# A change to a kernel

A Trainium2 kernel in Tile for eight cores. Each change is traced through the code before it is run; then its result is given, and at the end why.

## The reference

~~~python
import math
import jax, jax.numpy as jnp
from jax import lax
import numpy as np
D_MODEL = 4096
BATCH = 1
SEQ = 256
DEPTH = 1
CHUNK = 64
Q_BLOCK = 128
HEAD_DIM = 128
ATTN_WIDTH = D_MODEL // 2
ATTN_HEADS = ATTN_WIDTH // HEAD_DIM
RNN_WIDTH = D_MODEL // 2
RNN_BLOCKS = 16
RNN_BLOCK_DIM = RNN_WIDTH // RNN_BLOCKS
CONV_W = 4
RG_C = 8.0
N_BRANCH = 2
EPS = 1e-6
IN_SPLITS = (ATTN_WIDTH, ATTN_WIDTH, ATTN_WIDTH, ATTN_WIDTH, ATTN_HEADS, RNN_WIDTH, RNN_WIDTH)
IN_COLS = sum(IN_SPLITS)
kernel_name = "hybrid_fox_rglru_gated_merge"
def _rms(xf, eps=EPS):
    return xf * lax.rsqrt(jnp.mean(jnp.square(xf), axis=-1, keepdims=True) + eps)
def _split_cols(p):
    idx = np.cumsum(IN_SPLITS)[:-1].tolist()
    return jnp.split(p, idx, axis=-1)
def _forgetting_attention(q, k, v, log_f):
    B, H, S, Dh = q.shape
    n_blocks = S // Q_BLOCK
    scale = 1.0 / math.sqrt(Dh)
    F = jnp.cumsum(log_f, axis=-1)
    k_pos = jnp.arange(S)
    def block(i):
        start = i * Q_BLOCK
        q_blk = lax.dynamic_slice_in_dim(q, start, Q_BLOCK, axis=2)
        F_q = lax.dynamic_slice_in_dim(F, start, Q_BLOCK, axis=2)
        s = jnp.einsum('bhqd,bhkd->bhqk', q_blk, k) * scale
        s = s + (F_q[..., :, None] - F[..., None, :])
        q_pos = start + jnp.arange(Q_BLOCK)
        mask = q_pos[:, None] >= k_pos[None, :]
        s = jnp.where(mask, s, jnp.float32(-1e30))
        p = jax.nn.softmax(s, axis=-1)
        return jnp.einsum('bhqk,bhkd->bhqd', p, v)
    out = lax.map(block, jnp.arange(n_blocks))
    out = jnp.transpose(out, (1, 2, 0, 3, 4)).reshape(B, H, S, Dh)
    return out
def _causal_depthwise_conv(x, w, b):
    S = x.shape[1]
    xp = jnp.pad(x, ((0, 0), (CONV_W - 1, 0), (0, 0)))
    out = b
    for tap in range(CONV_W):
        out = out + xp[:, tap:tap + S, :] * w[tap]
    return out
def _rg_lru(xr, w_rg_a, b_rg_a, w_rg_x, b_rg_x, lru_lambda):
    B, S, W = xr.shape
    xb = xr.reshape(B, S, RNN_BLOCKS, RNN_BLOCK_DIM)
    r = jax.nn.sigmoid(jnp.einsum('bsnd,nde->bsne', xb, w_rg_a).reshape(B, S, W) + b_rg_a)
    i = jax.nn.sigmoid(jnp.einsum('bsnd,nde->bsne', xb, w_rg_x).reshape(B, S, W) + b_rg_x)
    log_a = -RG_C * r * jax.nn.softplus(-lru_lambda)
    a = jnp.exp(log_a)
    mult = jnp.sqrt(-jnp.expm1(2.0 * log_a))
    bx = mult * (i * xr)
    def combine(left, right):
        a_l, b_l = left
        a_r, b_r = right
        return a_l * a_r, a_r * b_l + b_r
    _, h = lax.associative_scan(combine, (a, bx), axis=1)
    return h
def setup_float32(seed: int = 0) -> dict:
    key = jax.random.key(0)
    ks = jax.random.split(key, 24)
    D = D_MODEL
    f32 = jnp.float32
    nrm = lambda k, shape, s: jax.random.normal(k, shape, f32) * s
    x = nrm(ks[0], (BATCH, SEQ, D), 1.0)
    c = nrm(ks[1], (BATCH, D), 1.0)
    w_ada = nrm(ks[2], (D, 3 * D), 0.5 * D ** -0.5)
    b_ada = nrm(ks[3], (3 * D,), 0.02)
    norm_w = 1.0 + nrm(ks[4], (D,), 0.02)
    w_in = nrm(ks[5], (D, IN_COLS), D ** -0.5)
    b_f = 3.0 + nrm(ks[6], (ATTN_HEADS,), 0.5)
    q_norm_w = 1.0 + nrm(ks[7], (HEAD_DIM,), 0.02)
    k_norm_w = 1.0 + nrm(ks[8], (HEAD_DIM,), 0.02)
    conv_w = nrm(ks[9], (CONV_W, RNN_WIDTH), CONV_W ** -0.5)
    conv_b = nrm(ks[10], (RNN_WIDTH,), 0.02)
    w_rg_a = nrm(ks[11], (RNN_BLOCKS, RNN_BLOCK_DIM, RNN_BLOCK_DIM), RNN_BLOCK_DIM ** -0.5)
    b_rg_a = nrm(ks[12], (RNN_WIDTH,), 0.02)
    w_rg_x = nrm(ks[13], (RNN_BLOCKS, RNN_BLOCK_DIM, RNN_BLOCK_DIM), RNN_BLOCK_DIM ** -0.5)
    b_rg_x = nrm(ks[14], (RNN_WIDTH,), 0.02)
    a_base = jax.random.uniform(ks[15], (RNN_WIDTH,), f32, 0.9, 0.999)
    sig_l = a_base ** (1.0 / RG_C)
    lru_lambda = jnp.log(sig_l) - jnp.log1p(-sig_l)
    w_br_attn = nrm(ks[16], (ATTN_WIDTH, D), ATTN_WIDTH ** -0.5)
    w_br_rnn = nrm(ks[17], (RNN_WIDTH, D), RNN_WIDTH ** -0.5)
    w_gate = nrm(ks[18], (D, N_BRANCH * D), D ** -0.5)
    b_gate = nrm(ks[19], (N_BRANCH * D,), 0.02)
    w_out = nrm(ks[20], (D, D), D ** -0.5)
    return {"x": x, "c": c, "w_ada": w_ada, "b_ada": b_ada, "norm_w": norm_w,
            "w_in": w_in, "b_f": b_f, "q_norm_w": q_norm_w, "k_norm_w": k_norm_w,
            "conv_w": conv_w, "conv_b": conv_b, "w_rg_a": w_rg_a, "b_rg_a": b_rg_a,
            "w_rg_x": w_rg_x, "b_rg_x": b_rg_x, "lru_lambda": lru_lambda,
            "w_br_attn": w_br_attn, "w_br_rnn": w_br_rnn, "w_gate": w_gate,
            "b_gate": b_gate, "w_out": w_out}
def reference_float32(x, c, w_ada, b_ada, norm_w, w_in, b_f, q_norm_w, k_norm_w, conv_w, conv_b,
              w_rg_a, b_rg_a, w_rg_x, b_rg_x, lru_lambda, w_br_attn, w_br_rnn, w_gate,
              b_gate, w_out):
    dt = x.dtype
    f32 = jnp.float32
    B, S, D = x.shape
    mod = jnp.dot(jax.nn.silu(c.astype(f32)), w_ada.astype(f32)) + b_ada.astype(f32)
    shift, scale, gate_res = jnp.split(mod, 3, axis=-1)
    for _layer in range(DEPTH):
        h = _rms(x.astype(f32)) * norm_w.astype(f32)
        h = (h * (1.0 + scale[:, None, :]) + shift[:, None, :]).astype(dt)
        proj = jnp.einsum('bsd,de->bse', h, w_in)
        q, k, v, z_a, f_logit, x_r, z_r = _split_cols(proj)
        def heads(t):
            return t.reshape(B, S, ATTN_HEADS, HEAD_DIM).transpose(0, 2, 1, 3).astype(f32)
        qh = _rms(heads(q)) * q_norm_w.astype(f32)
        kh = _rms(heads(k)) * k_norm_w.astype(f32)
        vh = heads(v)
        log_f = jax.nn.log_sigmoid(f_logit.astype(f32) + b_f.astype(f32))
        log_f = jnp.transpose(log_f, (0, 2, 1))
        att = _forgetting_attention(qh, kh, vh, log_f)
        att = att.transpose(0, 2, 1, 3).reshape(B, S, ATTN_WIDTH)
        y_a = (att * jax.nn.silu(z_a.astype(f32))).astype(dt)
        y_a = jnp.einsum('bsw,wd->bsd', y_a, w_br_attn)
        xc = _causal_depthwise_conv(x_r.astype(f32), conv_w.astype(f32), conv_b.astype(f32))
        hr = _rg_lru(xc, w_rg_a.astype(f32), b_rg_a.astype(f32), w_rg_x.astype(f32),
                     b_rg_x.astype(f32), lru_lambda.astype(f32))
        y_r = (hr * jax.nn.silu(z_r.astype(f32))).astype(dt)
        y_r = jnp.einsum('bsw,wd->bsd', y_r, w_br_rnn)
        g = jax.nn.sigmoid(jnp.einsum('bsd,de->bse', h, w_gate).astype(f32) + b_gate.astype(f32))
        g_a, g_r = jnp.split(g, N_BRANCH, axis=-1)
        merged = (g_a * y_a.astype(f32) + g_r * y_r.astype(f32)).astype(dt)
        out = jnp.einsum('bsd,de->bse', merged, w_out)
        x = (x.astype(f32) + gate_res[:, None, :] * out.astype(f32)).astype(dt)
    return x
_drawn_inputs = setup_float32
def setup_float32(seed=0):
    import zlib
    import numpy as np
    out = dict(_drawn_inputs(seed))
    spreads = {}
    factors = {'b_ada': 3.884,
     'norm_w': 8.0,
     'b_f': 6.715,
     'q_norm_w': 8.0,
     'k_norm_w': 8.0,
     'conv_b': 6.569,
     'w_rg_a': 2.871,
     'b_rg_a': 64.0,
     'b_rg_x': 41.322,
     'b_gate': 21.846}
    for name, (base, spread) in spreads.items():
        noise = np.random.default_rng([zlib.crc32(name.encode()), seed]).standard_normal(out[name].shape)
        drawn = base * np.exp(spread * noise) if base else spread * noise
        out[name] = __import__('jax').numpy.asarray(drawn.astype(out[name].dtype))
    for name, factor in factors.items():
        out[name] = (out[name] * factor).astype(out[name].dtype)
    return out
def setup_inputs():
    return {k: jnp.asarray(v).astype(jnp.bfloat16) for k, v in setup_float32(0).items()}
def reference(**inputs):
    out = reference_float32(**{k: v.astype(jnp.float32) for k, v in inputs.items()})
    return jax.tree.map(lambda v: v.astype(jnp.bfloat16), out)
~~~

## The kernel

This version passes the check below. Parts that the changes do not touch are left out, as marked.

~~~python
import math
from concourse import bass, mybir
from concourse.libnrt import PhysicalAddress, logical_to_physical_core_id
AF = mybir.ActivationFunctionType
ALU = mybir.AluOpType
AX = mybir.AxisListType
ET = mybir.EngineType
BF = mybir.dt.bfloat16
F32 = mybir.dt.float32
C8 = ("core_a", "core_b", "hbm")
EPS = 1e-6
GROUPS = [list(range(8))]
# ... lines 13 to 17 left out
        "conv_b": (C8,),
        "w_rg_a": (C8, None, None),
        "b_rg_a": (C8,),
        "w_rg_x": (C8, None, None),
        "b_rg_x": (C8,),
        "lru_lambda": (C8,),
        "w_br_attn": (None, C8),
        "w_br_rnn": (None, C8),
        "w_out": (None, C8),
    }
R_BM, R_NW, R_C, N1 = 0, 64, 96, 128
# ... lines 29 to 35 stand in the diff
        logical_to_physical_core_id(base + r, arm.node_id_4 & 1, trn_type="TRN2") for r in range(8)
    ]
def remote_dst(ap, phys, sem):
    pa = PhysicalAddress.from_phys(phys)
    return bass.Dst(ap, rid=pa.rid, pnc=pa.pnc, write_sem=sem.sem)
def all_gather(tc, cc, sem, src, slot):
    for arm in tc.SwitchCoreId([ET.Pool], n=256):
        rank, cores = chip_cores(arm)
        me = arm.pa.phys
        near = [p for p in cores if p % 8 // 4 == me % 8 // 4]
        far = [p for p in cores if p % 8 // 4 != me % 8 // 4]
        cc.remote_dma_fused([
            bass.RemoteDMATransfer(dma_engine_mask=mask, src=src, dsts=[remote_dst(slot(rank), p, sem) for p in ps])
            for mask, ps in ((NEAR_MASK, near), (FAR_MASK, far))
        ])
def gather_to_first(tc, cc, sem, src, slot, acquire):
    for arm in tc.SwitchCoreId([ET.Pool], n=256):
        rank, cores = chip_cores(arm)
        same = cores[0] % 8 // 4 == arm.pa.phys % 8 // 4
        if rank:
            cc.remote_dma_fused([
                bass.RemoteDMATransfer(dma_engine_mask=0xFFFF if same else FAR_MASK, src=src,
                                       dsts=[remote_dst(slot(rank), cores[0], sem)])
            ])
        else:
            cc.wait_entry_barrier(synchronizes=acquire)
            cc.wait_inc(sem, 3 * 16 + 4 * 8, acquire=acquire)
class Stream:
    def __init__(self, tc, pool, nc, items):
        self.tc, self.pool, self.nc, self.items = tc, pool, nc, items
        self.tiles = {}
        self.pos = 0
        self.last = []
    def fill(self, limit=None):
# ... lines 70 to 76 stand in the diff
                d = self.nc.sync.dma_start(out=dst(v), in_=src, allow_slow_non_contiguous=True)
                self.throttle(d)
                names.append(d)
            self.last.append(names[0])
            self.tiles[key] = v
    def throttle(self, d):
        if len(self.last) >= DEPTH:
            self.tc.add_manual_dep(
                d.ins, self.last[-DEPTH].ins.name,
                mybir.DependencyInfo(mybir.DependencyClass.Sync, mybir.DependencyReason.DATA),
                reason="loads in flight")
    def get(self, key):
        return self.tiles[key]
    def done(self, key):
        del self.tiles[key]
        self.fill()
def kernel(tc, ins, outs):
    nc = tc.nc
    ins = {k: v[tuple(slice(None) for _ in v.shape)] for k, v in ins.items()}
    out = outs[0][:, :, :]
    x = ins["x"]
    w_ada, w_in, w_gate = ins["w_ada"], ins["w_in"], ins["w_gate"]
    b_ada, b_gate = ins["b_ada"], ins["b_gate"]
    with (
        tc.sbuf_pool(name="const", bufs=1) as cp,
        tc.sbuf_pool(name="big", bufs=1) as bigp,
        tc.sbuf_pool(name="tmp", bufs=3) as tp,
        tc.sbuf_pool(name="wts", bufs=WBUFS) as wp,
        tc.psum_pool(name="psum", bufs=1) as pp,
    ):
        ctx = tc.manual_schedule(engines=None)
        ctx.__enter__()
        pid = nc.sync.partition_id()
        def bank(i, dtype=F32):
            return pp.tile([128, 512 if dtype == F32 else 1024], dtype, name=f"b{i}", tag=f"b{i}")
        def mm(o, l, r, start, stop):
            nc.tensor.matmul(o, l, r, start=start, stop=stop, skip_group_check=True)
        rows0 = cp.tile([16, 128], BF, name="rows0")
        rows1 = cp.tile([N1, 128], BF, name="rows1")
# ... lines 116 to 142 stand in the diff
        ld(rows1, R_C, 32, c_flat, nc.gpsimd)
        onesf = cp.tile([128, 128], F32, name="onesf")
        nc.vector.memset(onesf[:], 1.0)
        def flat(k, c):
            return lambda t: t[:, 0:k * c].rearrange("p (k c) -> p k c", k=k)
        whole = lambda v: v
        items = []
        ada_rows = w_ada[bass.ds(pid % 2 * 2048, 2048), :]
        def ada(P):
            col = pid // 4 * 4096 + pid // 2 % 2 * 256 + P * 512
            for g in range(2):
                src = ada_rows[g * 1024:(g + 1) * 1024, bass.ds(col, 256)].rearrange("(k p) c -> p k c", p=128)
                items.append((("m", P, g), flat(8, 256), [(whole, src)]))
        def inB(P):
            src = w_in[P * 512:(P + 1) * 512, :].rearrange("(k p) c -> p k c", p=128)
            items.append((("B", P), lambda t: t[:, 0:2048].rearrange("p (k s c) -> p k s c", s=2, k=4), [
                ((lambda v, s=s: v[:, :, s]), src[:, :, bass.ds(pid * 256 + 8208 + s * 2048, 256)])
                for s in range(2)]))
# ... lines 161 to 184 stand in the diff
        for eh in range(2):
            for nm in ("w_br_rnn", "w_br_attn"):
                for g in range(2):
                    src = ins[nm][g * 1024:(g + 1) * 1024, eh * 256:(eh + 1) * 256].rearrange(
                        "(k p) c -> p k c", p=128)
                    items.append(((nm, eh, g), flat(8, 256), [(whole, src)]))
        for e in range(4):
            v = ins["w_out"].rearrange("(r e p) c -> e p r c", r=8, e=4, p=128)
            for g in range(2):
# ... lines 194 to 201 stand in the diff
        lnh = cp.tile([128, 1], F32, name="lnh")
        nc.vector.memset(lnh[:], math.log(0.5))
        xpad = cp.tile([128, 2, 260], F32, name="xpad")
        nc.vector.memset(xpad[:, :, 0:3], 0.0)
        def silu_c(dst, src):
            nc.scalar.activation(dst, src, AF.Exp, scale=-1.0)
            nc.vector.tensor_scalar(dst, dst, 1e30, 1.0, ALU.min, ALU.add)
            nc.vector.reciprocal(dst, dst)
            nc.vector.tensor_mul(dst, dst, src)
        mps = bank(7)
        def modulation(P, *gs):
            for g in gs or range(2):
                w = W.get(("m", P, g))
                for k in range(8):
                    kc = g * 8 + k
                    for e in range(2):
                        mm(mps[:, 2 * P + e:2 * P + e + 1], w[:, k, e * 128:(e + 1) * 128], cs[:, kc:kc + 1],
                           P == 0 and kc == 0 and e == 0, kc == 15)
                W.done(("m", P, g))
            if g == 0:
                return
            mine = cp.tile([128, 2], F32, name=f"mine{P}")
# ... lines 224 to 241 stand in the diff
        nc.vector.tensor_copy(ch[:], t0[:, 0:16])
        csh = cp.tile([128, 16], F32, name="csh")
        silu_c(csh[:], ch[:])
        cs = cp.tile([128, 16], BF, name="cs")
        nc.vector.tensor_copy(cs[:], csh[:])
        ss = cp.tile([128, 2], F32, name="ss")
        for h in range(2):
            sq = tp.tile([128, 512], BF, name="sq", tag="sq")
            if h:
                nc.vector.scalar_tensor_tensor(sq[:], xres[:, h, :], 1.0, xres[:, h, :], ALU.mult, ALU.mult,
                                               accum_out=ss[:, h:h + 1])
            else:
# ... lines 254 to 271 stand in the diff
        nc.scalar.activation(rstd[:], rstd[:], AF.Exp, scale=-0.5)
        rdiag = cp.tile([128, 256], F32, name="rdiag")
        for h in range(2):
            nc.vector.tensor_scalar(rdiag[:, h * 128:(h + 1) * 128], ident[:], rstd[:, h:h + 1], None, ALU.mult)
        rps_b = bank(4)
        mm(rps_b[:, 0:256], onesf[:], rdiag[:], True, True)
        warm_up(5)
        rstd_b = cp.tile([128, 256], F32, name="rstd_b")
        hT = bigp.tile([128, 32, 256], BF, name="hT", tag="S2")
        def modulate(P):
            rb = rstd_b[:] if P else rps_b[:, 0:256]
            es = cp.tile([128, 4, 2], F32, name=f"es{P}")
            nc.vector.tensor_add(es[:], ev[P][:, :, 0, :], ev[P][:, :, 1, :])
            ef = es[:].rearrange("p (t u) e -> p t (u e)", t=2)
            nc.vector.tensor_add(ef, ef, vec1[:, R_BM:R_BM + 64].rearrange("p (t k) -> p t k", t=2)[
                :, :, 4 * P:4 * P + 4])
            sh = es[:, 0:2, :].rearrange("p u e -> p (u e)")
            am = cp.tile([128, 4], F32, name=f"am{P}")
            nc.vector.scalar_tensor_tensor(am[:], es[:, 2:4, :].rearrange("p u e -> p (u e)"), 1.0,
                                           vec1[:, R_NW + 4 * P:R_NW + 4 * P + 4], ALU.add, ALU.mult)
# ... lines 292 to 298 stand in the diff
        mask = cp.tile([128, 128], BF, name="mask")
        nc.gpsimd.memset(mask[:], 0.0)
        nc.gpsimd.affine_select(out=mask[:], in_=mask[:], pattern=[[-1, 128]], compare_op=ALU.is_ge,
                                fill=-1e30, base=0, channel_multiplier=1)
        tri = cp.tile([128, 256], BF, name="tri")
        nc.gpsimd.memset(tri[:], 1.0)
        nc.gpsimd.affine_select(out=tri[:], in_=tri[:], pattern=[[1, 256]], compare_op=ALU.is_ge,
                                fill=0.0, base=0, channel_multiplier=-1)
        onesb = cp.tile([128, 128], BF, name="onesb")
        nc.vector.memset(onesb[:], 1.0)
        pid_g = nc.gpsimd.partition_id()
        bf_row = cp.tile([1, 2], BF, name="bf_row")
        bgr_row = cp.tile([1, 512], BF, name="bgr_row")
        wrg = cp.tile([128, 4, 128], BF, name="wrg")
        csf = cp.tile([128, 32], F32, name="csf")
        def small_loads():
            g = nc.gpsimd
            ld(rows2, R_GA, 4, b_gate[bass.ds(pid_g * 512, 512)], g)
            ld(rows2, R_GB, 4, b_gate[bass.ds(pid_g * 512 + 4096, 512)], g)
# ... lines 318 to 322 left out
            ld(rows2, R_LM, 2, ins["lru_lambda"], g)
            ld(rows2, R_QN, 1, ins["q_norm_w"], g)
            ld(rows2, R_KN, 1, ins["k_norm_w"], g)
            yield
            g.dma_start(out=bf_row[:], in_=ins["b_f"][None, :])
            g.dma_start(out=bgr_row[:], in_=b_ada[bass.ds(pid_g * 512 + 8192, 512)][None, :])
            yield
            g.dma_start(out=wrg[:, 0:2, :], in_=ins["w_rg_a"].rearrange("n d e -> d n e"))
            g.dma_start(out=wrg[:, 2:4, :], in_=ins["w_rg_x"].rearrange("n d e -> d n e"))
            yield
# ... lines 333 to 339 stand in the diff
                for k in range(4):
                    kc = 4 * P + k
                    for e in range(2):
                        mm(acc[nm][:, e * 256:(e + 1) * 256], w[:, k, s, e * 128:(e + 1) * 128], hT[:, kc, :],
                           kc == 0 and e == 0, kc == 31)
            W.done(("B", P))
        def proj_A(P, *hfs):
            for hf in hfs or range(2):
                w = W.get(("A", P, hf))
                for k in range(2):
                    kc = 4 * P + hf * 2 + k
                    for s, nm in ((1, "k"), (0, "q"), (3, "za")):
                        for e in range(2):
# ... lines 353 to 359 stand in the diff
        sp4 = cp.tile([128, 2], F32, name="sp4")
# ... lines 361 to 373 stand in the diff
            if P == 5:
                mm(mps[:, 64:64 + N2], rows2[:], ident[0:N2, 0:N2], False, True)
                nc.vector.tensor_copy(vec[:], mps[:, 64:64 + N2])
                nc.vector.tensor_scalar(hv[:], vec[:], 0.5, None, ALU.mult)
                lam = vec[:, R_LM:R_LM + 2]
                nc.scalar.activation(spt[:], lam, AF.Abs)
                nc.scalar.activation(spt[:], spt[:], AF.Exp, scale=-1.0)
                nc.scalar.activation(spt[:], spt[:], AF.Ln, bias=1.0)
                nc.vector.tensor_scalar(sp4[:], lam, -1.0, 0.0, ALU.mult, ALU.max)
                nc.vector.tensor_add(sp4[:], sp4[:], spt[:])
                nc.vector.tensor_scalar(sp4[:], sp4[:], 4.0, None, ALU.mult)
                nc.vector.tensor_scalar(nsp4[:], sp4[:], -1.0, None, ALU.mult)
                nc.vector.tensor_scalar(qw[:], vec[:, R_QN:R_QN + 1], 1.0 / math.sqrt(128.0), None, ALU.mult)
            proj_B(P)
            if P == 7:
# ... lines 389 to 395 stand in the diff
        def silu2(i, nm):
            nc.scalar.activation(sz[:, i, :], acc[nm][:], AF.Tanh, scale=0.5)
            nc.vector.scalar_tensor_tensor(sz[:, i, :], sz[:, i, :], 1.0, acc[nm][:], ALU.add, ALU.mult)
        nc.scalar.copy(xpad[:, :, 3:259], acc["xr"][:].rearrange("p (n s) -> p n s", n=2))
        nc.scalar.preload_act_table_set("exp_and_others")
        for n in range(2):
            nc.vector.tensor_scalar(xc[:, n, :], xpad[:, n, 3:259], vec[:, R_CW + 6 + n:R_CW + 7 + n],
                                    vec[:, R_CB + n:R_CB + n + 1], ALU.mult, ALU.add)
        for t in (2, 1, 0):
            for n in range(2):
                nc.vector.scalar_tensor_tensor(xc[:, n, :], xpad[:, n, t:t + 256],
                                               vec[:, R_CW + 2 * t + n:R_CW + 2 * t + n + 1], xc[:, n, :],
                                               ALU.mult, ALU.add)
        nc.vector.tensor_copy(xcb[:], xc[:])
# ... lines 410 to 457 stand in the diff
                nc.scalar.activation(tr[:, gi, n, :], rps[gi][:, n * 256:(n + 1) * 256], AF.Tanh, scale=0.5,
                                     bias=hv[:, rb + n:rb + n + 1])
        av = cp.tile([128, 2, 256], F32, name="av")
        tl = cp.tile([128, 2, 256], F32, name="tl")
        for n in range(2):
            nc.scalar.activation(tl[:, n, :], tr[:, 0, n, :], AF.Tanh, scale=sp4[:, n:n + 1], bias=sp4[:, n:n + 1])
        nc.scalar.preload_act_table_set("natural_log_exp_and_others")
        rq = cp.tile([128, 2, 512], F32, name="rq")
        for i in range(2):
            nc.scalar.activation(rq[:, i, :], ssq[i][:], AF.Ln, scale=1.0 / 128, bias=epst[:])
        for i in range(2):
            nc.scalar.activation(rq[:, i, :], rq[:, i, :], AF.Exp, scale=-0.5)
        nc.scalar.activation(az[:], az[:], AF.Exp, scale=-1.0)
        nc.scalar.activation(az[:], az[:], AF.Ln, bias=1.0)
        for n in range(2):
            nc.scalar.activation(av[:, n, :], tr[:, 0, n, :], AF.Exp, scale=nsp4[:, n:n + 1], bias=nsp4[:, n:n + 1])
        qn = cp.tile([128, 512], F32, name="qn")
        kn = cp.tile([128, 512], F32, name="kn")
        nc.vector.scalar_tensor_tensor(qn[:], acc["q"][:], qw[:], rq[:, 0, :], ALU.mult, ALU.mult)
        nc.vector.scalar_tensor_tensor(kn[:], acc["k"][:], vec[:, R_KN:R_KN + 1], rq[:, 1, :], ALU.mult, ALU.mult)
        nc.vector.tensor_add(nlf[:], nlf[:], az[:])
        nlh = cp.tile([128, 4], BF, name="nlh")
# ... lines 480 to 483 left out
        nlfb = cp.tile([128, 2, 4, 128], BF, name="nlfb")
        for t in range(2):
            for i in range(4):
                nc.vector.tensor_scalar(nlfb[:, t, i, :], onesb[:], nll[:, t, i:i + 1], None, ALU.mult)
        m2 = cp.tile([128, 2, 256], F32, name="m2")
        nc.vector.tensor_mul(m2[:], av[:], av[:])
        nc.vector.scalar_tensor_tensor(m2[:], m2[:], 1.0, tl[:], ALU.add, ALU.mult)
        nc.vector.tensor_scalar(m2[:], m2[:], 1e-19, None, ALU.max)
        m2f = m2[:].rearrange("p n s -> p (n s)")
        nc.scalar.activation(m2f, m2f, AF.Ln)
# ... lines 494 to 501 stand in the diff
            s = sc[hh]
            mm(s[:, 0:128], q_[:, 0:128], k_[:, 0:128], True, False)
            mm(s[:, 0:128], ident[:], mask[:], False, False)
            mm(s[:, 256:512], q_[:, 128:256], k_, False, False)
            mm(s[:, 384:512], ident[:], mask[:], False, False)
            for t in range(2):
                mm(s[:, 0:128], nlfb[:, t, hh, :], tri[:, 0:128], False, t == 1)
                mm(s[:, 256:512], nlfb[:, t, hh, :], tri[:], False, False)
                mm(s[:, 384:512], nlfb[:, t, 2 + hh, :], tri[:, 0:128], False, t == 1)
        nm = cp.tile([128, 4], F32, name="nm")
        rsum = cp.tile([128, 4], F32, name="rsum")
        pr = cp.tile([128, 2, 384], BF, name="pr")
        blocks = []
        for hh in range(2):
            for qb in range(2):
                i = hh * 2 + qb
                src = sc[hh][:, 256 * qb:256 * qb + 128 * (qb + 1)]
                dst = pr[:, hh, 128 * qb:128 * qb + 128 * (qb + 1)]
                blocks.append((i, dst))
                nc.vector.tensor_reduce(nm[:, i:i + 1], src, AX.X, ALU.max, negate=True)
                nc.scalar.activation(dst, src, AF.Exp, bias=nm[:, i:i + 1], accum_out=rsum[:, i:i + 1])
# ... lines 523 to 530 stand in the diff
        ya_t = cp.tile([128, 2, 256], BF, name="ya_t")
        for n in range(2):
            nc.vector.tensor_tensor_scan(hs[:, n, :], av[:, n, :], bx[:, n, :], 0.0, ALU.mult, ALU.add)
        nc.vector.scalar_tensor_tensor(yr_t[:], hs[:], 0.5, sz[:, 0, :].rearrange("p (n s) -> p n s", n=2),
                                       ALU.mult, ALU.mult)
        yg = bigp.tile([128, 2, 8, 2, 256], BF, name="yg", tag="S0")
        c2 = tc.collective(replica_groups=GROUPS, shared_outs=[yg[:]], sems=2)
        cc2 = c2.__enter__()
        ptp = bank(2, BF)
        for hh in range(2):
            for b in range(3):
                nc.tensor.transpose(ptp[:, (hh * 3 + b) * 128:(hh * 3 + b + 1) * 128],
                                    pr[:, hh, b * 128:(b + 1) * 128], ident[:])
        pT = cp.tile([128, 2, 384], BF, name="pT")
# ... lines 545 to 554 stand in the diff
            mm(o[:, 0:128], v0, pT[:, hh, 0:128], hh == 0, True)
            mm(o[:, 128:256], v0, pT[:, hh, 128:256], False, False)
            mm(o[:, 128:256], v1, pT[:, hh, 256:384], False, True)
        nc.vector.scalar_tensor_tensor(ya_t[:].rearrange("p n s -> p (n s)"), att[:], 0.5, sz[:, 1, :],
                                       ALU.mult, ALU.mult)
# ... lines 560 to 567 stand in the diff
            w = W.get(("gr", g))
            for k in range(4):
                kc = g * 4 + k
                if kc == 0:
                    nc.vector.tensor_scalar(gacc[:], w[:, k, :], csf[:, 0:1], None, ALU.mult)
                else:
                    nc.vector.scalar_tensor_tensor(gacc[:], w[:, k, :], csf[:, kc:kc + 1], gacc[:],
                                                   ALU.mult, ALU.add)
            W.done(("gr", g))
        for g in range(5):
            res_gate(g)
        ones_row = onesb[0:1, :]
        gb = cp.tile([128, 512], F32, name="gb")
        mgg = bigp.tile([128, 4, 8, 256], BF, name="mgg", tag="S1")
        c3 = tc.collective(replica_groups=GROUPS, shared_outs=[mgg[:]], sems=4)
        cc3 = c3.__enter__()
        for e in range(4):
            bps = bank((1, 3, 0, 7)[e])
            ec = slice(e % 2 * 128, e % 2 * 128 + 128)
            for b, nm_ in enumerate(("w_br_rnn", "w_br_attn")):
                for g in range(2):
                    w = W.get((nm_, e // 2, g))
                    for k in range(8):
                        kc = g * 8 + k
                        mm(bps[:, b * 256:(b + 1) * 256], w[:, k, ec], yg[:, b, kc // 2, kc % 2, :],
                           b == 0 and kc == 0, kc == 15)
                    if e % 2:
                        W.done((nm_, e // 2, g))
            m1 = tp.tile([128, 2, 256], F32, name="m1", tag="sq")
            mg = cp.tile([128, 256], BF, name=f"mg{e}")
            nc.vector.scalar_tensor_tensor(m1[:, 0, :], th[1][:, e, :], 1.0, bps[:, 0:256], ALU.add, ALU.mult)
            nc.vector.scalar_tensor_tensor(m1[:, 1, :], th[0][:, e, :], 1.0, bps[:, 256:512], ALU.add, ALU.mult)
            nc.vector.tensor_add(mg[:], m1[:, 0, :], m1[:, 1, :])
            all_gather(tc, cc3, cc3.sems[e], mg[:], lambda r: mgg[:, e, r])
            if e:
                cc3.wait_inc(cc3.sems[e - 1], 64, acquire=[mgg[:, e - 1]])
            if e < 3:
                res_gate(5 + e)
        cc3.wait_inc(cc3.sems[3], 64, acquire=[mgg[:, 3]])
        c3.__exit__(None, None, None)
        gbp = bank(2)
        mm(gbp[:], onesf[:], gacc[:], True, False)
        mm(gbp[:], ones_row, bgr_row[:], False, True)
        nc.scalar.activation(gb[:], gbp[:], AF.Copy, scale=0.5)
        og = bigp.tile([128, 8192], BF, name="og", tag="S2")
        c4 = tc.collective(replica_groups=GROUPS, shared_outs=[og[:]], sems=3)
        cc4 = c4.__enter__()
        ops = [(0, 0, 512, bank(4)), (1, 0, 256, bank(5)), (1, 256, 256, bank(6))]
        stores = []
        def finish(i):
# ... lines 618 to 621 left out
            dst = og[:, lo:lo + 8 * cn].rearrange("p (r c) -> p r c", r=8)
            nc.vector.tensor_mul(o1[:, 0:cn], ps[:, 0:cn], gb[:, sl])
            nc.vector.tensor_add(dst[:, 0], o1[:, 0:cn], xres[:, h, sl])
            gather_to_first(tc, cc4, cc4.sems[i], dst[:, 0], lambda r: dst[:, r], [dst])
            stores.append((out[0, h * 128:(h + 1) * 128, :].rearrange("p (r c) -> p r c", r=8)[:, :, sl], dst))
        def out_proj(i, *es):
            h, c0, cn, ps = ops[i]
            for e in es:
                for g in range(2):
                    w = W.get(("wo", e, g))
                    for k in range(4):
                        mm(ps[:, 0:cn], mgg[:, e, g * 4 + k, h * 128:(h + 1) * 128],
# ... lines 634 to 637 left out
        for other in tc.Switch({ET.SP: (pid + 7) // 8}, n=2):
# ... lines 639 to 643 left out
~~~

## The check

Each version is built for the chip and then run in the instruction-level simulator with its race detector on. The run must end, and the outputs must be finite and agree with the reference within bounds. A version can fail by a data race, a semaphore race, a deadlock, NaN or inf, wrong values, a read of memory that it has not written, or a refusal by the build. The simulator fills memory that was never written with NaN and refuses most reads of bytes that still belong to an earlier tile. Tile gives a tile its slot at its first write; tiles of one tag take their slots in the order in which the code first writes them, while other ready work may be reordered; a deadlock over slots is found when the kernel is built.

## Change 1, to the kernel above

~~~diff
--- before.py
+++ after.py
@@ -29,7 +29,6 @@
 R_GA, R_GB, R_CW, R_CB, R_BA, R_BX, R_LM, R_QN, R_KN, N2 = 0, 4, 8, 16, 18, 20, 22, 24, 25, 26
 WBUFS = 21
 DEPTH = 3
-ND = 3
 def chip_cores(arm):
     base = arm.logical - arm.logical % 8
     return arm.logical % 8, [
@@ -70,7 +69,12 @@
         while self.pos < len(self.items) and len(self.tiles) < WBUFS and (limit is None or self.pos < limit):
             key, shape, parts = self.items[self.pos]
             self.pos += 1
-            t = self.pool.tile([128, 2064], BF, name="w", tag="w")
+            if key is None:
+                d = self.nc.sync.dma_start(out=shape, in_=parts)
+                self.throttle(d)
+                self.last.append(d)
+                continue
+            t = self.pool.tile([128, 2048], BF, name="w", tag="w")
             v = shape(t)
             names = []
             for i, (dst, src) in enumerate(parts):
@@ -116,27 +120,29 @@
         rows2 = cp.tile([N2, 128], BF, name="rows2")
         def ld(t, r, n, src, eng):
             eng.dma_start(out=t[r:r + n, :], in_=src.rearrange("(a b) -> a b", b=128))
-        x_sb = bigp.tile([128, 2 * ND + 1, 1024], BF, name="x_sb", tag="S0")
-        xr = x_sb[:, 0:ND].rearrange("p n (h c) -> p n h c", h=2)
-        xTd = x_sb[:, ND:2 * ND].rearrange("p n (k s) -> p n k s", k=4)
-        xTo = x_sb[:, 2 * ND].rearrange("p (k s) -> p k s", k=4)
+        xr = bigp.tile([128, 8, 2, 512], BF, name="xr", tag="S0")
+        xT = bigp.tile([128, 8, 4, 256], BF, name="xT", tag="S1")
         xres = cp.tile([128, 2, 512], BF, name="xres")
-        def load_x(dst, col, eng):
-            return eng.dma_start(out=dst, in_=x[0, :, bass.ds(col, 512)].rearrange("(h p) c -> p h c", p=128))
+        def x_cols(col):
+            return x[0, :, bass.ds(col, 512)].rearrange("(h p) c -> p h c", p=128)
         for q in range(2):
-            load_x(xr[:, q], q * 512, nc.scalar)
+            nc.scalar.dma_start(out=xr[:, q], in_=x_cols(q * 512))
         nc.scalar.preload_act_table_set("natural_log_exp_and_others")
         c_flat = ins["c"].rearrange("a b -> (a b)")
         ld(rows0, 0, 16, c_flat[bass.ds(pid % 2 * 2048, 2048)], nc.sync)
-        xdma = load_x(xres[:], pid * 512, nc.sync)
+        xdma = nc.sync.dma_start(out=xres[:], in_=x_cols(pid * 512))
+        frow = cp.tile([128, 4, 16], BF, name="frow")
+        nc.sync.dma_start(out=frow[:], in_=w_in[bass.ds(pid * 512, 512), 8192:8208].rearrange(
+            "(k p) c -> p k c", p=128), allow_slow_non_contiguous=True)
+        pid_v = nc.vector.partition_id()
         ident = cp.tile([128, 128], BF, name="ident")
         nc.gpsimd.memset(ident[:], 1.0)
         nc.gpsimd.affine_select(out=ident[:], in_=ident[:], pattern=[[-1, 128]], compare_op=ALU.is_equal,
                                 fill=0.0, base=0, channel_multiplier=1)
         ev = [cp.tile([128, 4, 2, 2], F32, name=f"ev{P}") for P in range(8)]
-        xT = bigp.tile([128, 8, 4, 256], BF, name="xT", tag="S1")
+        fall = cp.tile([128, 8, 4, 16], BF, name="fall")
         sg = cp.tile([128, 8, 2], F32, name="sg")
-        c1 = tc.collective(replica_groups=GROUPS, shared_outs=[e[:] for e in ev] + [xT[:], sg[:]], sems=10)
+        c1 = tc.collective(replica_groups=GROUPS, shared_outs=[e[:] for e in ev] + [fall[:], sg[:]], sems=10)
         cc1 = c1.__enter__()
         ld(rows1, R_BM, 64, b_ada[0:8192], nc.gpsimd)
         ld(rows1, R_NW, 32, ins["norm_w"], nc.gpsimd)
@@ -161,24 +167,33 @@
         def inA(P, hf):
             r0 = P * 512 + hf * 256
             src = w_in[r0:r0 + 256, :].rearrange("(k p) c -> p k c", p=128)
-            items.append((("A", P, hf), lambda t: t[:, 0:2064].rearrange("p (k s c) -> p k s c", k=2, s=4), [
-                ((lambda v, k=k: v[:, k, :, 0:256]), src[:, k, 0:8192].rearrange("p (s c) -> p s c", s=4)[
-                    :, :, bass.ds(pid * 256, 256)]) for k in range(2)] + [
-                (lambda v: v[:, :, 2, 256:258], src[:, :, bass.ds(pid * 2 + 8192, 2)])]))
+            items.append((("A", P, hf), lambda t: t[:, 0:2048].rearrange("p (k s c) -> p k s c", k=2, s=4), [
+                ((lambda v, k=k: v[:, k]), src[:, k, 0:8192].rearrange("p (s c) -> p s c", s=4)[
+                    :, :, bass.ds(pid * 256, 256)]) for k in range(2)]))
+        def in_x(q):
+            if q < 8:
+                items.append((None, xr[:, q], x_cols(q * 512)))
+        def gate0(e, j):
+            src = w_gate[j * 1024:(j + 1) * 1024, bass.ds(pid * 512 + e * 256, 256)].rearrange("(k p) c -> p k c", p=128)
+            items.append((("g0", e, j), flat(8, 256), [(whole, src)]))
         ada(0)
         for P in range(8):
             inB(P)
             inA(P, 0)
             if P == 0:
                 ada(1)
+            in_x(2 * P + 2)
             inA(P, 1)
+            in_x(2 * P + 3)
             if P + 2 < 8:
                 ada(P + 2)
-        for half in range(2):
-            for g in range(8):
-                src = w_gate[g * 512:(g + 1) * 512, bass.ds(pid * 512 + half * 4096, 512)].rearrange(
-                    "(k p) c -> p k c", p=128)
-                items.append((("g", half, g), flat(4, 512), [(whole, src)]))
+            if P >= 4:
+                gate0(0, P - 4)
+        for j in range(4):
+            gate0(1, j)
+        for g in range(8):
+            src = w_gate[g * 512:(g + 1) * 512, bass.ds(pid * 512 + 4096, 512)].rearrange("(k p) c -> p k c", p=128)
+            items.append((("g1", g), flat(4, 512), [(whole, src)]))
         for g in range(8):
             src = w_ada[g * 512:(g + 1) * 512, bass.ds(pid * 512 + 8192, 512)].rearrange("(k p) c -> p k c", p=128)
             items.append((("gr", g), flat(4, 512), [(whole, src)]))
@@ -194,8 +209,6 @@
                 items.append((("wo", e, g), flat(4, 512), [(whole, v[e][:, g * 4:g * 4 + 4, :])]))
         W = Stream(tc, wp, nc, items)
         W.last += [xdma]
-        W.fill(2)
-        W.last += [load_x(xr[:, q], q * 512, nc.sync) for q in range(2, ND)]
         W.fill()
         epst = cp.tile([128, 1], F32, name="epst")
         nc.vector.memset(epst[:], EPS)
@@ -224,18 +237,18 @@
             nc.vector.tensor_copy(mine[:], mps[:, 2 * P:2 * P + 2])
             all_gather(tc, cc1, cc1.sems[P], mine[:], lambda r: ev[P][:, r // 2, r % 2, :])
             cc1.wait_inc(cc1.sems[P], 64, acquire=[ev[P][:]])
-        def transpose_x(src, dst, b, copy):
+        def transpose_x(q, b, copy):
             t = bank(b, BF)
             for i in range(4):
                 for h in range(2):
                     nc.tensor.transpose(t[:, i * 256 + h * 128:i * 256 + h * 128 + 128],
-                                        src[:, h, i * 128:(i + 1) * 128], ident[:])
-            copy(dst.rearrange("p k s -> p (k s)"), t[:])
+                                        xr[:, q, h, i * 128:(i + 1) * 128], ident[:])
+            copy(xT[:, q].rearrange("p k s -> p (k s)"), t[:])
         def warm_up(n):
             t = bank(0)
             for _ in range(n):
                 mm(t[:], ident[:], xr[:, 0, 0, :], True, True)
-        transpose_x(xr[:, 0], xTd[:, 0], 1, nc.vector.tensor_copy)
+        transpose_x(0, 1, nc.vector.tensor_copy)
         t0 = bank(4, BF)
         nc.tensor.transpose(t0[:, 0:16], rows0[:], ident[0:16, 0:16])
         ch = cp.tile([128, 16], F32, name="ch")
@@ -254,18 +267,16 @@
                 nc.scalar.activation(sq[:], xres[:, h, :], AF.Square, accum_out=ss[:, h:h + 1])
         all_gather(tc, cc1, cc1.sems[8], ss[:], lambda r: sg[:, r, :])
         cc1.wait_inc(cc1.sems[8], 64, acquire=[sg[:]])
-        transpose_x(xres, xTo, 2, nc.scalar.copy)
-        transpose_x(xr[:, 1], xTd[:, 1], 3, nc.vector.tensor_copy)
+        all_gather(tc, cc1, cc1.sems[9], frow[:], lambda r: fall[:, r])
+        transpose_x(1, 3, nc.vector.tensor_copy)
         warm_up(3)
         modulation(0, 0)
         modulation(0, 1)
-        all_gather(tc, cc1, cc1.sems[9], xTo, lambda r: xT[:, r])
+        cc1.wait_inc(cc1.sems[9], 64, acquire=[fall[:]])
         vec1 = cp.tile([128, N1], F32, name="vec1")
         mm(mps[:, 128:128 + N1], rows1[:], ident[:], False, True)
         nc.vector.tensor_copy(vec1[:], mps[:, 128:128 + N1])
         warm_up(4)
-        for q in range(2, ND):
-            transpose_x(xr[:, q], xTd[:, q], 5, nc.scalar.copy)
         rstd = cp.tile([128, 2], F32, name="rstd")
         nc.vector.tensor_reduce(rstd[:], sg[:].rearrange("p r h -> p h r"), AX.X, ALU.add)
         nc.scalar.activation(rstd[:], rstd[:], AF.Ln, scale=1.0 / 4096, bias=epst[:])
@@ -292,7 +303,7 @@
             for k in range(4):
                 kc = 4 * P + k
                 ht = tp.tile([128, 256], F32, name="ht", tag="ht")
-                nc.vector.scalar_tensor_tensor(ht[:], (xTd if P < ND else xT)[:, P, k, :], am[:, k:k + 1], rb, ALU.mult, ALU.mult)
+                nc.vector.scalar_tensor_tensor(ht[:], xT[:, P, k, :], am[:, k:k + 1], rb, ALU.mult, ALU.mult)
                 nc.scalar.activation(hT[:, kc, :], ht[:], AF.Identity, bias=sh[:, k:k + 1])
         modulate(0)
         nc.vector.tensor_copy(rstd_b[:], rps_b[:, 0:256])
@@ -333,7 +344,9 @@
             yield
         small = small_loads()
         acc = {"xr": bank(0), "zr": bank(1), "za": bank(2), "q": bank(5), "k": bank(6)}
-        vps = [bank(3), bank(4)]
+        vps = bank(3)
+        fw = cp.tile([128, 32, 2], BF, name="fw")
+        nc.vector.tensor_copy(fw[:], fall[:].rearrange("p r k c -> p (r k) c")[:, :, bass.ds(pid_v * 2, 2)])
         def proj_B(P):
             w = W.get(("B", P))
             for s, nm in enumerate(("xr", "zr")):
@@ -353,7 +366,9 @@
                             mm(acc[nm][:, e * 256:(e + 1) * 256], w[:, k, s, e * 128:(e + 1) * 128], hT[:, kc, :],
                                kc == 0 and e == 0, kc == 31)
                     for h in range(2):
-                        mm(vps[h][:, 0:258], hT[:, kc, h * 128:(h + 1) * 128], w[:, k, 2, :], kc == 0, kc == 31)
+                        ht = hT[:, kc, h * 128:(h + 1) * 128]
+                        mm(vps[:, h * 256:(h + 1) * 256], ht, w[:, k, 2, :], kc == 0 and h == 0, kc == 31)
+                        mm(mps[:, 32 + 2 * h:34 + 2 * h], ht, fw[:, kc, :], False, False)
                 W.done(("A", P, hf))
         vec = cp.tile([128, N2], F32, name="vec")
         hv = cp.tile([128, N2], F32, name="hv")
@@ -361,13 +376,42 @@
         spt = cp.tile([128, 2], F32, name="spt")
         nsp4 = cp.tile([128, 2], F32, name="nsp4")
         qw = cp.tile([128, 1], F32, name="qw")
+        th = [cp.tile([128, 4, 256], F32, name=f"th{h}") for h in range(2)]
+        gps = {}
+        pieces = iter([("g0", 0, j) for j in range(4)] + [("g0", 1, j) for j in range(4)] + [
+            ("g1", g) for g in range(8)])
+        def gate_piece():
+            key = next(pieces)
+            w = W.get(key)
+            if key[0] == "g0":
+                _, eh, j = key
+                if j == 0:
+                    gps[0, eh] = bank(4 if eh == 0 else 0)
+                for k in range(8):
+                    kc = j * 8 + k
+                    for e in range(2):
+                        mm(gps[0, eh][:, e * 256:(e + 1) * 256], w[:, k, e * 128:(e + 1) * 128], hT[:, kc, :],
+                           kc == 0 and e == 0, kc == 31)
+            else:
+                g = key[1]
+                if g == 0:
+                    gps[1, 0], gps[1, 1] = bank(5), bank(6)
+                for k in range(4):
+                    kc = g * 4 + k
+                    for e in range(4):
+                        mm(gps[1, e // 2][:, (e % 2) * 256:(e % 2) * 256 + 256], w[:, k, e * 128:(e + 1) * 128],
+                           hT[:, kc, :], kc == 0 and e % 2 == 0, kc == 31)
+            W.done(key)
+        def gate_tanh(half):
+            for e in range(4):
+                rb = (R_GA, R_GB)[half] + e
+                nc.scalar.activation(th[half][:, e, :], gps[half, e // 2][:, (e % 2) * 256:(e % 2) * 256 + 256],
+                                     AF.Tanh, scale=0.5, bias=hv[:, rb:rb + 1])
         for P in range(8):
             if P:
                 modulate(P)
             if 1 <= P < 7:
                 modulation(P + 1)
-                if P == ND - 1:
-                    cc1.wait_inc(cc1.sems[9], 64, acquire=[xT[:]])
                 next(small)
             if P == 1:
                 silu_c(csf[:], vec1[:, R_C:R_C + 32])
@@ -389,7 +433,15 @@
                 break
             if P == 0:
                 modulation(1)
-            proj_A(P)
+            if P < 3:
+                transpose_x(2 * P + 2, 4, nc.scalar.copy)
+                proj_A(P, 0)
+                transpose_x(2 * P + 3, 4, nc.scalar.copy)
+                proj_A(P, 1)
+            else:
+                proj_A(P)
+            if P >= 4:
+                gate_piece()
         sz = cp.tile([128, 2, 512], F32, name="sz")
         xc = cp.tile([128, 2, 256], F32, name="xc")
         xcb = cp.tile([128, 2, 256], BF, name="xcb")
@@ -410,48 +462,31 @@
         silu2(0, "zr")
         proj_A(7)
         for h in range(2):
-            mm(vps[h][:, 256:258], onesb[0:1, :], bf_row[:], False, True)
+            mm(mps[:, 32 + 2 * h:34 + 2 * h], onesb[0:1, :], bf_row[:], False, True)
         c1.__exit__(None, None, None)
-        th = [cp.tile([128, 4, 256], F32, name=f"th{h}") for h in range(2)]
-        gps = {}
-        def gate_piece(half, g):
-            if g == 0:
-                gps[half] = [bank(0), bank(7)] if half == 0 else [bank(5), bank(6)]
-            w = W.get(("g", half, g))
-            for k in range(4):
-                kc = g * 4 + k
-                for e in range(4):
-                    mm(gps[half][e // 2][:, (e % 2) * 256:(e % 2) * 256 + 256], w[:, k, e * 128:(e + 1) * 128],
-                       hT[:, kc, :], kc == 0 and e % 2 == 0, kc == 31)
-            W.done(("g", half, g))
-        def gate_tanh(half):
-            for e in range(4):
-                rb = (R_GA, R_GB)[half] + e
-                nc.scalar.activation(th[half][:, e, :], gps[half][e // 2][:, (e % 2) * 256:(e % 2) * 256 + 256],
-                                     AF.Tanh, scale=0.5, bias=hv[:, rb:rb + 1])
         sqk = cp.tile([128, 2, 512], BF, name="sqk")
         nc.scalar.activation(sqk[:, 1, :], acc["k"][:], AF.Square)
         nc.scalar.activation(sqk[:, 0, :], acc["q"][:], AF.Square)
         zf = cp.tile([128, 2, 2], F32, name="zf")
         zff = zf[:].rearrange("p a b -> p (a b)")
         v_sb = cp.tile([128, 2, 256], BF, name="v_sb")
-        for h in range(2):
-            nc.vector.tensor_copy(zf[:, h, :], vps[h][:, 256:258])
-            nc.vector.tensor_copy(v_sb[:, h, :], vps[h][:, 0:256])
+        nc.vector.tensor_copy(zff, mps[:, 32:36])
+        nc.vector.tensor_copy(v_sb[:].rearrange("p h c -> p (h c)"), vps[:])
         az = cp.tile([128, 4], F32, name="az")
         nlf = cp.tile([128, 4], F32, name="nlf")
         nc.vector.tensor_scalar(nlf[:], zff, -1.0, 0.0, ALU.mult, ALU.max)
         nc.vector.scalar_tensor_tensor(az[:], nlf[:], 2.0, zff, ALU.mult, ALU.add)
         silu2(1, "za")
-        gate_piece(0, 0)
+        gate_piece()
+        gate_piece()
         rps = [bank(1), bank(2)]
         for gi in range(2):
             for n in range(2):
                 mm(rps[gi][:, n * 256:(n + 1) * 256], wrg[:, gi * 2 + n, :], xcb[:, n, :], n == 0, True)
-        ssq = [bank(3), bank(4)]
+        ssq = [bank(3), bank(7)]
         for i in range(2):
             mm(ssq[i][:], onesb[:], sqk[:, i, :], True, True)
-        gate_piece(0, 1)
+        gate_piece()
         tr = cp.tile([128, 2, 2, 256], F32, name="tr")
         for gi, rb in ((0, R_BA), (1, R_BX)):
             for n in range(2):
@@ -494,8 +529,8 @@
         nc.scalar.activation(m2f, m2f, AF.Exp, scale=0.5, bias=lnh[:])
         bx = tr[:, 1, :, :]
         nc.vector.scalar_tensor_tensor(bx, bx, 1.0, xc[:], ALU.add, ALU.mult)
-        gate_piece(0, 2)
-        gate_piece(0, 3)
+        gate_piece()
+        gate_piece()
         sc = [bank(1), bank(3)]
         for hh in range(2):
             q_, k_ = qn[:, hh * 256:(hh + 1) * 256], kn[:, hh * 256:(hh + 1) * 256]
@@ -523,8 +558,8 @@
         for i, dst in blocks:
             nc.vector.reciprocal(rsum[:, i:i + 1], rsum[:, i:i + 1])
             nc.vector.tensor_scalar(dst, dst, rsum[:, i:i + 1], None, ALU.mult)
-        gate_piece(0, 4)
-        gate_piece(0, 5)
+        gate_piece()
+        gate_piece()
         nc.vector.tensor_mul(bx, bx, m2[:])
         hs = tl
         yr_t = cp.tile([128, 2, 256], BF, name="yr_t")
@@ -545,10 +580,8 @@
         nc.vector.tensor_copy(pT[:].rearrange("p a b -> p (a b)"), ptp[:, 0:768])
         all_gather(tc, cc2, cc2.sems[0], yr_t[:], lambda r: yg[:, 0, r])
         cc2.wait_inc(cc2.sems[0], 64, acquire=[yg[:, 0]])
-        gate_piece(0, 6)
-        gate_piece(0, 7)
         gate_tanh(0)
-        att = bank(4)
+        att = bank(7)
         for hh in range(2):
             o = att[:, hh * 256:(hh + 1) * 256]
             v0, v1 = v_sb[:, 0, hh * 128:(hh + 1) * 128], v_sb[:, 1, hh * 128:(hh + 1) * 128]
@@ -560,8 +593,8 @@
         all_gather(tc, cc2, cc2.sems[1], ya_t[:], lambda r: yg[:, 1, r])
         cc2.wait_inc(cc2.sems[1], 64, acquire=[yg[:, 1]])
         c2.__exit__(None, None, None)
-        for g in range(8):
-            gate_piece(1, g)
+        for _ in range(6):
+            gate_piece()
         gate_tanh(1)
         gacc = cp.tile([128, 512], F32, name="gacc")
         def res_gate(g):
~~~

### Trace

1. Hunks in order.
 - `ND` goes.
 - `Stream.fill` gains a `key is None` branch, and the `w` tile shrinks from 2064 to 2048 columns.
 - `x_sb` becomes `xr` (S0) and a local `xT` (S1). New `frow` and `fall`; `fall` replaces `xT` in c1's shared outs.
 - `inA` drops the forget columns. `in_x` and `gate0` are new, and gate items move between P rounds.
 - The separate x loads and `W.fill(2)` go.
 - `transpose_x` takes q. Sem 9 now gathers `frow`, and its wait moves earlier.
 - `modulate` reads `xT` only.
 - `vps` becomes one bank (3). `fw` is new. Forget logits go to `mps[:, 32:36]` in bank 7.
 - `gate_piece` becomes an iterator over banks 4, 0, 5, 6, partly called inside the P loop.
 - `ssq[1]` and `att` move from bank 4 to bank 7.

2. Stream fill. Does the new branch leave `throttle` with a bad operand? `W.last += [xdma]`, where `xdma` is a `dma_start` result, and the branch appends the same kind of object, so `self.last[-DEPTH].ins.name` resolves.
 Initial order, with the live tile count in brackets: m0 (2), B0 (3), A00 (4), m1 (6), x2, A01 (7), x3, m2 (9), B1 (10), A10 (11), x4, A11 (12), x5, m3 (14), B2 (15), A20 (16), x6, A21 (17), x7, m4 (19), B3 (20), A30 (21). All x loads issue in the first fill, before any load has to wait for a freed slot. The throttle makes each wait for the load three back, an earlier one, so it adds no cycle on the SP queue.

3. Is each weight present when asked for? From P=3 the items run A31, m5, B4, A4, m6, g0(0,0), B5, A5, m7, g0(0,1), B6, A6, g0(0,2), B7, A7, g0(0,3), g0(1,0..3), g1, gr.
 Consumption at P=4 is m5, B4, A40, A41, g0(0,0); m6 sits one place ahead of g0(0,0) and is used at P=5. At P=6: m7, B6, A6, g0(0,2). The displacement is a few tiles against 21, and `done` refills one for one, so `W.get(key)` always finds its key.

4. Piece count. The loop calls `gate_piece` at P=4, 5, 6 (P=7 breaks first), then 2, 1, 2, 2 and 6 calls follow: 16. The iterator holds 4+4+8 = 16.
 Pieces 1–4 fill `gps[0,0]`, 5–8 `gps[0,1]`, and 9–10 begin g1 before `gate_tanh(0)`. Does an early piece read unwritten `hT`? P=4, j=0 reads kc 0–7; P=5, j=1 reads 8–15; P=6, j=2 reads 16–23, written by `modulate(4)` and `modulate(5)`. j=3 follows `modulate(7)`. Every chunk has been written.

5. x path. `transpose_x(0,1)` and `transpose_x(1,3)` come early; P=0 does q=2,3, P=1 q=4,5, P=2 q=6,7. `modulate(P)` reads `xT[:, P]`: P=2 needs q=2 from round 0, and P=7 needs q=7 from round 2. `proj_A(P, 0)` passes the tuple `(0,)`, which is truthy, so `hfs or range(2)` runs only hf 0. Each half runs once.

6. Forget weights. `frow` holds rows pid*512 + k*128 + p, columns 8192–8207, as [128,4,16]. `all_gather` writes `fall[:, r]`, also [128,4,16]. `"p r k c -> p (r k) c"` gives index 4r+k = kc, matching `hT[:, kc]`, and `bass.ds(pid_v * 2, 2)` ends at 16 for pid 7. The offset is 4·pid bytes, element-aligned.
 Sem 9: the passing waits expect 64 from eight senders; `fall` uses the same helper and eight senders. `cc1.wait_inc(cc1.sems[9], 64, acquire=[fall[:]])` precedes the `fw` copy in the code.
 Could Pool block itself? Its order is gather 8, wait 8, gather 9, gather 0, wait 0, wait 9. Gather 9's source needs only the SP load of `frow`, and gather 0's only PE and Vector work that does not use `fall`. All cores run that order, so the wait is met. The old wait at `P == ND - 1` goes with the old `xT` gather.

7. Forget logits in `mps`. No matmul there carries start: `mm(mps[:, 32 + 2 * h:34 + 2 * h], ht, fw[:, kc, :], False, False)`. Do stale bits make it add to rubbish? The first modulation matmul has start when `P == 0 and kc == 0 and e == 0`, with M=128. By the Trainium skill's PSUM page, `first_mm` clears the bits over the whole 2 KiB bank on the quadrants written, and a later matmul without it overwrites where the bit is clear.
 Used columns are 0–15, 64–89 and 128–255; 32–35 are untouched by others, and no later start enters bank 7 while `mps` lives. So kc=0 overwrites, kc=1..31 add, and the bias row adds `bf_row`. The copy `zff, mps[:, 32:36]` gives order h0c0, h0c1, h1c0, h1c1, which is zf's layout.
 PE writes 32:36 near Vector's reads of other `mps` columns. Both are accesses of one tile, so Tile's same-bank dependency tracking orders the two engines.

8. `vps`. Start is `kc == 0 and h == 0`; h=1 at kc=0 finds clear bits and overwrites columns 256–511. The copy to `v_sb` is 512 to 2×256. Bank 3's earlier `transpose_x(1, 3)` tile ends with its copy before `proj_A(0)`.

9. Bank reuse.
 - Bank 4: `t0`, `rps_b` (last read by the `rstd_b` copy), six transposes each ended by a copy, `gps[0,0]` from P=4 to `gate_tanh(0)`, then `ops`.
 - Bank 0: `acc["xr"]` is last read by the `xpad` copy; `gps[0,1]` starts at piece 5 and is read by `gate_tanh(0)`; then bps e=2.
 - Banks 5, 6: piece 9 opens them after `qn` and `kn` read `acc`; `gate_tanh(1)` precedes `ops`.
 - Bank 7: `mps` ends at the `zff` copy, `ssq[1]` ends at the `rq` Ln, then `att`, then bps e=3.
 None of these first writes precedes the old tile's last access in the code.

10. Gate maths. g0 block eh takes columns pid*512+eh*256, and `gps[half, e // 2]` with e%2 selects the right 128. j*1024 rows over 8 k give kc = 8j+k. The start of each bank is its first matmul; the second block of kc 0 overwrites on clear bits. `hv` is written at P=5, before either tanh.

11. Space. S0, S1 and S2 stay at 16384 each, as yg, mgg and hT already set that. `w` falls by 21×32 = 672; frow 128, fall 1024 and fw 128 add 1280: net +608. Printed tiles sum to big 49152 + wts 86016 + tmp 9216 + const about 65184 = 209568 bytes of about 208 KiB. The tile of lines 618–621 is left out, so the sum is not closed exactly; it fits if that tile shares a tmp tag.

12. The other new instruction kinds. `nc.vector.partition_id()` supplies a register offset to an SBUF copy on Vector; the Trainium skill does not forbid a register-held start, and the result is aligned. The `frow` load has 32-byte runs and carries the slow-pattern flag. `yg` over `xr` and `mgg` over `xT` come after the last reads: `warm_up(5)` and the q=7 transpose for `xr`, `modulate(7)` for `xT`.

13. Weighing. No step leads to a failure. The remaining doubts are the unprinted tile in step 11 and the register-offset copy on Vector. The riskiest new access is the start-less accumulation in `mps[:, 32:36]`, closed by `P == 0 and kc == 0 and e == 0` in `modulation`, which clears the bank first. The forecast is that the check passes.

Verdict before the run: it passes the check (chance of passing: 84 in 100).

### Result

The version passed the check.

## Why change 1 passed

A near version gave wrong values:

~~~text
AssertionError: relative error 2.049815e-01 > 2e-2
assert 0.20498154294719434 < 0.02
~~~

From that version to this one:

~~~diff
--- before.py
+++ after.py
@@ -581,5 +581,4 @@
         all_gather(tc, cc2, cc2.sems[0], yr_t[:], lambda r: yg[:, 0, r])
         cc2.wait_inc(cc2.sems[0], 64, acquire=[yg[:, 0]])
-        gate_piece()
         gate_tanh(0)
         att = bank(7)
@@ -595,5 +594,5 @@
         cc2.wait_inc(cc2.sems[1], 64, acquire=[yg[:, 1]])
         c2.__exit__(None, None, None)
-        for _ in range(4):
+        for _ in range(6):
             gate_piece()
         gate_tanh(1)
~~~

The version computes the gates in sixteen pieces: `pieces` yields four for block 0 of g0, four for block 1, and `for g in range(8)` for g1. Each call of `gate_piece()` takes one, so the calls, scattered over the kernel, must add up to sixteen. Nothing in the code checks that the calls suffice; leftover items of `pieces` are simply dropped. Here the P loop calls three (P=4, 5, 6), then 2, 1, 2 and 2 follow, ten before `gate_tanh(0)`, and `for _ in range(6)` brings the sixteenth before `gate_tanh(1)`.

The near version called one more before `gate_tanh(0)` and had `for _ in range(4)`: 11 + 4 = 15. Piece `("g1", 7)` was never run. Banks 5 and 6 then held sums over kc 0 to 27, without 28 to 31, and `gate_tanh(1)` read them as finished. `th[1]` multiplies the `w_br_rnn` product, so the RNN branch was gated wrongly: finite values, relative error 2.049815e-01. The message names only the error; the missing piece is read from the lines that differ. The rule comes from the code.

The start-less sums in `mps[:, 32:36]` hold as well: the first modulation matmul clears the bank's bits, as the PSUM page of the Trainium skill describes.

The trace in hindsight. The forecast was right. Step 4 decided it: three calls in the loop and 2+1+2+2+6 after it make 16, against 16 items, and ten precede `gate_tanh(0)`; both recount correctly. The near version's total is 15.

Step 6 is false in "Its order is gather 8, wait 8, gather 9": `cc.wait_inc` here only declares a count and holds no engine, so Pool has no waits in that order. This core's later reads of `fall` wait for the count instead, and the conclusion stands. The step also leaves out other work that stands behind gather 0, such as the Scalar `Exp` of `silu_c` and the weight loads; neither of these uses `fall`.

Step 11 rested on a left-out tile. Its sum is 64 bytes too high for the printed tiles, which recount to 209504 bytes with each rounded up to 32, and it does not mention that `nll`, from the left-out lines 480 to 483, is unprinted too. The pass settles that it fits. The register-offset copy left open in step 13 is settled for the build and simulator; it was not run on a chip.

To carry over. When a change spreads the pieces of one accumulation over scattered calls that draw from an iterator, add up the calls and compare them with the items, and check that each sum's last piece precedes its reader.
